# A change to a kernel

A Trainium2 kernel in raw Bass. Each change is traced through the code before it is run; then its result is given, and at the end why.

## The inputs

From the reference program:

~~~python
D_MODEL = 1024
BATCH = 1
SEQ = 256
DEPTH = 2
N_HEADS = 16
HEAD_DIM = D_MODEL // N_HEADS
ROPE_THETA = 10000.0
NORM_EPS = 1e-6
PLE_DIM = 256
N_MIXERS = 2
N_MOBA_LAYERS = (DEPTH + 1) // 2
N_NSA_LAYERS = DEPTH // 2
NEG_INF = -1e30
FORCE_SCORE = 1e30
MOBA_BLOCK = 256
MOBA_TOPK = 3
MOBA_Q_CHUNK = 16
MOBA_IN = 4 * D_MODEL
NSA_KV_GROUPS = 4
NSA_HEADS_PER_GROUP = N_HEADS // NSA_KV_GROUPS
NSA_KV_DIM = NSA_KV_GROUPS * HEAD_DIM
NSA_N_BRANCH = 3
CMP_LEN = 32
CMP_STRIDE = 16
CMP_HIDDEN = 4 * HEAD_DIM
SEL_BLOCK = 64
SEL_TOPN = 16
WINDOW = 512
NSA_Q_CHUNK = 64
NSA_IN = D_MODEL + 2 * NSA_N_BRANCH * NSA_KV_DIM + NSA_N_BRANCH * N_HEADS + D_MODEL
DEPTH_2 = 1
CHUNK = 64
MIX_WIDTH = D_MODEL
LRU_WIDTH = MIX_WIDTH // 2
LRU_BLOCKS = 8
LRU_BLOCK = LRU_WIDTH // LRU_BLOCKS
CONV_WIDTH = 4
LRU_C = 8.0
ATT_WIDTH = MIX_WIDTH - LRU_WIDTH
ATT_HEADS = 8
ATT_HEAD_DIM = ATT_WIDTH // ATT_HEADS
LEFT_CHUNKS = 8
BAND_CHUNKS = LEFT_CHUNKS + 1
REL_CLIP = 128
MEM_LEN = 256
def setup_inputs(seed=0):
    out = dict(first_inputs(seed))
    for name, value in second_inputs(seed + 1).items():
        if name != "x":
            out[name + "_2"] = value
    return out
def setup_inputs(seed=0):
    import zlib
    import numpy as np
    out = dict(_drawn_inputs(seed))
    spreads = {}
    factors = {'norm_gain': 6.655,
     'moba_q_gain': 8.0,
     'moba_k_gain': 8.0,
     'nsa_q_gain': 8.0,
     'nsa_k_gain': 8.0,
     'ple_gate_gain': 64.0,
     'gate_a_b_2': 64.0,
     'gate_x_b_2': 64.0,
     'norm_grp_a_2': 30.632,
     'norm_grp_b_2': 32.336,
     'norm_cross_2': 8.0,
     'norm_mem_2': 8.0,
     'norm_ffn_2': 28.376,
     'norm_final_2': 7.966,
     'norm_mix_2': 8.0,
     'conv_b_2': 8.0,
     'expert_u_2': 2.77}
    for name, (base, spread) in spreads.items():
        noise = np.random.default_rng([zlib.crc32(name.encode()), seed]).standard_normal(out[name].shape)
        drawn = base * np.exp(spread * noise) if base else spread * noise
        out[name] = __import__('jax').numpy.asarray(drawn.astype(out[name].dtype))
    for name, factor in factors.items():
        out[name] = (out[name] * factor).astype(out[name].dtype)
    return out
~~~

## The kernel

This version passes the check below. Parts that the changes do not touch are left out, as marked.

~~~python
import numpy as np
import concourse.bass as bass
from concourse import mybir
from contextlib import ExitStack
FP32 = mybir.dt.float32
F32R = mybir.dt.float32r
U32 = mybir.dt.uint32
ALU = mybir.AluOpType
ACT = mybir.ActivationFunctionType
AX = mybir.AxisListType
P = 128
T = 256
TT = T // P
D = 1024
KT = D // P
CW = 512
HEADS, HD = 16, 64
GROUPS = 4
EPS = 1e-6
NEG = -1e30
UC = CW // 2
UNIT = KT * UC
RING = 4
NCMP, CMP_LEN, CMP_STRIDE = 15, 32, 16
N_KEYS = 128
# ... lines 26 to 33 left out
SCALE = HD ** -0.5
MEM_HEADS, MEM_HD = 4, 256
STREAM = (["moba_in"] * 8 + ["moba_out"] * 2 + ["ple0"] * 2 + ["nsa_in"] * 7 + ["cmp"] * 2 + ["nsa_out"] * 2
# ... lines 37 to 39 left out
CMP_AT = STREAM.index("cmp") - 2
ORDER = list(range(CMP_AT)) + [CMP_AT + 2, CMP_AT + 3, CMP_AT, CMP_AT + 1] + list(range(CMP_AT + 4, NCHUNK))
RUN = [STREAM[c] if c not in (CMP_AT, CMP_AT + 1) else "nsa_z" for c in ORDER]
SPLIT_UNITS = [u for u in range(2 * NCHUNK) if RUN[u // 2] != "cmp"]
def split_before(u):
# ... lines 45 to 56 stand in the diff
        out[name] = (at, at + w)
        at += w
    return out, at
KEEP, NKEEP = columns(ident=128, iota=128, iota16=16)
TAB, NTAB = columns(cos=2 * 64, sin=2 * 64, cmp_cos=64, cmp_sin=64, causal=256, zeros=256,
                    cmp_mask=2 * 4 * 128, chunk_mask=256, half=2)
NORMS = ["norm0", "ple_gain0", "norm1", "ple_gain1", "mix", "grp", "mem", "cross", "ffn"]
SML, NSML = columns(**{n: 8 for n in NORMS}, moba_q=64, moba_k=64, nsa_q=64, nsa_k1=64, nsa_k2=64, nsa_k0=64,
                    conv_w=16, conv_b=4, gate_a_b=4, gate_x_b=4, lam=4, pe=32, pT=2 * 2 * 256)
FRT, NFRT = columns(bias=8 * 256, wp=2 * 2048, w2=256, glw=8 * 48, bd=2 * 4 * 128)
def build(nc, x_d, mem_d, keep_d, tab_d, sml_d, frt_d, final_d, w_d, sk_d, ex_d, out_d):
    ctx = ExitStack()
    with ctx:
        def sb(name, shape, dt=FP32):
            return ctx.enter_context(nc.sbuf_tensor(name, shape, dt))
        def sem(name):
            return ctx.enter_context(nc.semaphore(name))
        arena = sb("arena", [P, N_KEYS * T])
        raw = sb("raw", [P, 2, UNIT])
        whi = sb("whi", [P, 2, UNIT], F32R)
        wlo = sb("wlo", [P, 2, UNIT], F32R)
        hThi = sb("hThi", [P, KT, T], F32R)
        hTlo = sb("hTlo", [P, KT, T], F32R)
# ... lines 80 to 91 left out
        R = arena[:, base:base + 8192]
        rows = R.rearrange("p (t n) -> p t n", t=TT)
        QT = arena[:, base + 8192:base + 10240].rearrange("p (b t) -> p b t", t=T)
        KTb = arena[:, base + 10240:base + 12288].rearrange("p (b t) -> p b t", t=T)
        OR = arena[:, base + 12288:base + 14336].rearrange("p (t n) -> p t n", t=TT)
        S = arena[:, base + 14336:base + 16384]
        at_tab = base + 16384
# ... lines 99 to 101 left out
        hT = S.rearrange("p (k t) -> p k t", k=KT)
# ... lines 103 to 105 left out
        def tb(name, r=TAB, t=tab):
            return t[:, r[name][0]:r[name][1]]
        def sm(name):
            return tb(name, SML, sml)
        def fr(name):
            return frt[:, FRT[name][0]:FRT[name][1]]
        ident = tb("ident", KEEP, keep)
        half_of = tb("half")
# ... lines 114 to 121 left out
        bias = fr("bias").rearrange("p (h n) -> p h n", h=8)
        ss, var, root, rinv, tmp = (sc8[:, 16 * i:16 * i + 16] for i in range(5))
        mx = sc8[:, 80:84]
        sums = sc8[:, 84:96]
        rsum = sc8[:, 192:196]
        x_scale = sc8[:, 196:198]
# ... lines 128 to 133 stand in the diff
        sq = [S[:, 1024 * i:1024 * i + 1024].rearrange("p (t n) -> p t n", t=TT) for i in range(2)]
        bank = [ctx.enter_context(nc.psum_tensor(f"bank{i}", [P, 512], FP32)) for i in range(8)]
        w_loaded = [sem(f"w_loaded{i}") for i in range(RING)]
        x_loaded, tab_loaded, frt_loaded, mem_loaded = sem("x_loaded"), sem("tab_loaded"), sem("frt_loaded"), sem("mem_loaded")
        sk_loaded, final_loaded = sem("sk_loaded"), sem("final_loaded")
        hi_ready, lo_ready = sem("hi_ready"), sem("lo_ready")
        hThi_ready = sem("hThi_ready")
        piece_rows, part_squares = sem("piece_rows"), sem("part_squares")
        piece_done, silu_ready, hT_kept = sem("piece_done"), sem("silu_ready"), sem("hT_kept")
        piece_hi = [sem(f"piece_hi{u}") for u in range(4)]
        piece_lo = [sem(f"piece_lo{u}") for u in range(4)]
# ... lines 145 to 150 left out
        proj_done, takenA, takenV = sem("proj_done"), sem("takenA"), sem("takenV")
        rows_ready, tr_done, tr_taken = sem("rows_ready"), sem("tr_done"), sem("tr_taken")
        ss_ready, var_ready, root_ready = sem("ss_ready"), sem("var_ready"), sem("root_ready")
        scale_ready = sem("scale_ready")
        s_done, m_ready, p_ready, pt_done, pt_ready, o_done, o_taken = (
            sem(n) for n in ("s_done", "m_ready", "p_ready", "pt_done", "pt_ready", "o_done", "o_taken"))
        ple_done, ple_taken = sem("ple_done"), sem("ple_taken")
        z_ready, gl_done, gl_exp = sem("z_ready"), sem("gl_done"), sem("gl_exp")
        hid_gelu, hidT_done, hidT_ready, cmp_done = (sem(n) for n in ("hid_gelu", "hidT_done", "hidT_ready", "cmp_done"))
        cmp_ready = sem("cmp_ready")
        sq_ready, roped, turn_loaded = sem("sq_ready"), sem("roped"), sem("turn_loaded")
        dup_done, dup_taken = sem("dup_done"), sem("dup_taken")
# ... lines 163 to 168 stand in the diff
        hot_ready, wt_done, wt_taken = sem("hot_ready"), sem("wt_done"), sem("wt_taken")
        aex_loaded = [sem(f"aex_loaded{i}") for i in range(4)]
        auhi_ready, aulo_ready, aa_done, aa_gelu = (sem(n) for n in ("auhi_ready", "aulo_ready", "aa_done", "aa_gelu"))
        wm_taken = sem("wm_taken")
        a_done, a_gelu, g_ready, v_done = sem("a_done"), sem("a_gelu"), sem("g_ready"), sem("v_done")
        out_ready, out_stored = sem("out_ready"), sem("out_stored")
# ... lines 175 to 195 left out
        def groups_nsa():
            for g in range(GROUPS):
                a = g // 2
                for r in range(4):
                    h = 4 * g + r
                    for t in range(TT):
# ... lines 202 to 205 left out
                        for br, col in ((1, 1792), (2, 2304)):
                            jobs.append(dict(q=q, k=[keys(g % 2, 2 * (br - 1) + a, odd_nsa, nk)], nk=nk,
                                             mask=tb("causal")[:, 256 - nk:256], scale=SCALE,
                                             v=[rows[:, kb, col + HD * g:col + HD * g + HD] for kb in range(t + 1)]))
# ... lines 210 to 217 stand in the diff
                        b = h // 2
                        jobs.append(dict(q=[QT[:, b, P * t:P * t + P]], k=[keys(h % 2, b, odd_mix, nk)], nk=nk,
                                         mask=bias[:, h, 256 - nk:256], scale=SCALE,
# ... lines 221 to 223 left out
        def groups_mem():
            for h0 in range(0, MEM_HEADS, 2):
                for t in range(TT):
                    jobs = [dict(q=[QT[:, 2 * h + k, P * t:P * t + P] for k in range(2)],
                                 k=[KTb[:, 2 * h + k, :] for k in range(2)], nk=T, mask=tb("zeros"),
                                 scale=MEM_HD ** -0.5,
# ... lines 230 to 232 left out
        PHASES, FIRST_JOB, n_groups, n_jobs = [], [], 0, 0
# ... lines 234 to 248 left out
        def destinations(c):
# ... lines 250 to 252 left out
            if s in ("moba_in", "nsa_in"):
# ... lines 254 to 258 left out
                return [rows[:, t, at:at + CW] for t in range(TT)]
            if s == "mix_in":
# ... lines 261 to 267 stand in the diff
                return [vmem[:, t, CW * i:CW * i + CW] for t in range(TT)]
            if s in ("mem_k", "mem_q", "query"):
                dst = {"mem_k": KTb, "mem_q": QT, "query": QP}[s]
# ... lines 271 to 276 left out
        ROPED = [first_of("moba_in") + i for i in range(4)] + [first_of("nsa_in") + i for i in range(1, 5)]
        ROPE_COLS = [512] * 6 + [256] * 2
# ... lines 279 to 282 left out
        xpad = R[:, 0:4 * 260].rearrange("p (b t) -> p b t", b=4)
        xc = R[:, 1056:2080].rearrange("p (b t) -> p b t", b=4)
        gg = R[:, 2080:3104].rearrange("p (b t) -> p b t", b=4)
        ix = R[:, 3104:4128].rearrange("p (b t) -> p b t", b=4)
        low, high = ([bank[i + b // 2][:, T * (b % 2):T * (b % 2) + T] for b in range(4)] for i in (4, 6))
# ... lines 288 to 293 stand in the diff
        QP = R[:, 0:4096].rearrange("p (b t) -> p b t", b=16)
        SCR = R[:, 4096:8192].rearrange("p (t b n) -> p t b n", t=TT, b=16)
# ... lines 296 to 315 left out
        def tr_rows(src, out, gain):
            for t in range(TT):
                for h in range(2):
                    yield dict(blocks=[src[:, t, P * (4 * h + b):P * (4 * h + b) + P] for b in range(4)],
                               at=(slice(None), slice(4 * h, 4 * h + 4), slice(P * t, P * t + P)),
                               out=out[:, 4 * h:4 * h + 4, P * t:P * t + P],
                               gain=None if gain is None else sm(gain)[:, 4 * h:4 * h + 4], rows=t + 1)
# ... lines 323 to 331 left out
        def tr_nsa_k():
            for t in range(TT):
                odd = rows[:, :, 1024:1536].rearrange("p a (b q) -> p a b q", b=2)[:, :, :, P * t:P * t + P]
                yield dict(blocks=[rows[:, t, c:c + P] for c in (1536, 1664, 2048, 2176)],
                           out=KTb[:, 0:4, P * t:P * t + P], gain=None, rows=1, odd=odd)
# ... lines 337 to 368 stand in the diff
                        gain=None if gain is None else sm(gain)[:, 2 * u:2 * u + 2])
        def pieces_before(name):
# ... lines 371 to 377 stand in the diff
        def units_before(name):
            return 2 * first_of(FEEDS[name])
# ... lines 380 to 386 left out
        def tr_all(name):
            return tr_base(name)[0] + len(TR[NAMES.index(name)][1])
# ... lines 389 to 405 left out
        def _(sp_):
# ... lines 407 to 409 left out
            def load(u):
                if u >= RING:
                    if u - RING in SPLIT_UNITS:
                        sp_.wait_ge(lo_ready, split_before(u - RING) + 1)
                    else:
                        sp_.wait_ge(proj_done, u - RING + 1)
                sp_.dma_start(slots[u % RING], w_d[2 * ORDER[u // 2] + u % 2]).then_inc(w_loaded[u % RING], 16)
            for u in range(RING):
                load(u)
            sp_.dma_start(tab, tab_d).then_inc(turn_loaded, 16)
            for u in range(RING, 2 * NCHUNK):
# ... lines 421 to 429 stand in the diff
                load(u)
            for i in range(NA):
                if i < 2:
                    sp_.wait_ge(lo_ready, len(SPLIT_UNITS) - 3)
                elif i < 4:
                    sp_.wait_ge(lo_ready, len(SPLIT_UNITS) - 2)
# ... lines 436 to 480 left out
        def _(pe):
            mm = nc.tensor.matmul
            def transposes(name, some=slice(None)):
                groups, signals = tr_base(name)
                for i, g in list(enumerate(TR[NAMES.index(name)][1]))[some]:
                    n = groups + i
                    pe.wait_ge(rows_ready, signals + g["rows"])
                    if n >= 2:
                        pe.wait_ge(tr_taken, n - 1)
                    for b, src in enumerate(g["blocks"]):
                        last = nc.tensor.transpose(bank[4 + n % 2][:, P * b:P * b + P], src, ident)
                    last.then_inc(tr_done, 1)
# ... lines 493 to 497 left out
                        last = nc.tensor.transpose(p["bank"][:, T * b + P * t:T * b + P * t + P],
                                                   p["src"][:, t, P * k:P * k + P], ident)
# ... lines 500 to 542 left out
            def project(c, between=None, pieces=None, inner=None):
# ... lines 544 to 548 left out
                for half in range(2):
# ... lines 550 to 555 left out
                    if c in UNITWISE:
                        unit_by_tokens(c, half, inner if half == 1 else None)
                        continue
# ... lines 559 to 569 stand in the diff
                            pe.wait_ge(hTlo_dve, parts_all(stage[0]) // 2)
                            stage[0] = None
# ... lines 572 to 585 left out
            def activations(name):
                pe.wait_ge(hThi_ready, parts_all(name))
                stage[0] = name
# ... lines 589 to 616 left out
            def four_pieces(name, rows_done):
                pe.wait_ge(piece_rows, rows_done)
                for u in range(4):
                    piece(name, u)
# ... lines 621 to 695 left out
            def last_added(name, following):
                pe.wait_ge(takenV, taken_before(first_of(name) + 2, "V"))
                piece(following, 3)
            def last_ple(layer, following):
                pe.wait_ge(ple_taken, 4 * layer + 4)
                piece(following, 3)
# ... lines 702 to 753 left out
            pe.wait_ge(tr_taken, tr_all("cmp_k"))
            pe.wait_ge(cmp_ready, 1)
# ... lines 756 to 766 stand in the diff
            for g in range(2):
                if g == 1:
                    pe.wait_ge(u_ready, 1)
                for b in range(4):
# ... lines 771 to 786 stand in the diff
            project(c + 2)
            project(c + 3, lambda: four_pieces("cross", 4))
            project(c + 4, pieces=("cross", None))
            project(c + 5)
            pe.wait_ge(takenA, taken_before(first_of("mem_o"), "A"))
# ... lines 792 to 911 left out
                        G.tensor_tensor(hTlo[g["at"]], hT[g["at"]], hThi[g["at"]], ALU.subtract).then_inc(hTlo_pool, 1)
# ... lines 913 to 944 left out
        def _(act):
            A = nc.scalar.activation
            count = [0, 0, 0]
            def step(ins):
                count[0] += 1
                ins.then_inc(achain, 1)
                act.wait_ge(achain, count[0])
            def roots(n):
                count[1] += 1
                act.wait_ge(var_ready, count[1])
                A(root[:, 0:n], var[:, 0:n], ACT.Sqrt).then_inc(root_ready, 1)
            def squares(src, width, parts=1, scratch=S):
                for t in range(TT):
                    for q in range(parts):
                        last = A(scratch[:, 0:width], src[:, t, width * q:width * q + width], ACT.Square,
                                 accum_out=ss[:, parts * t + q:parts * t + q + 1])
                        if not (t == TT - 1 and q == parts - 1):
                            step(last)
                last.then_inc(ss_ready, 1)
            def split():
                if count[2] == len(SPLIT_UNITS):
                    return
                u = SPLIT_UNITS[count[2]]
                count[2] += 1
                act.wait_ge(w_loaded[u % RING], 16 * (u // RING + 1))
                if count[2] > 2:
                    act.wait_ge(proj_done, SPLIT_UNITS[count[2] - 3] + 1)
                A(whi[:, u % 2, :], slots[u % RING], ACT.Copy).then_inc(hi_ready, 1)
            def split_on(c):
                split()
                split()
            def take(c, func=ACT.Copy, scale=1.0, split_first=True):
                if c not in ACROSS and split_first:
                    split_on(c)
                for j, dst in enumerate(destinations(c)):
                    if c in ACROSS:
                        split()
                    act.wait_ge(proj_done, 2 * c + (j + 1 if c in ACROSS and c not in CROSSED else 2))
                    src = bank[2 * (c % 2) + j][:, :]
                    if c in ROPED:
                        n = ROPED.index(c)
                        if n >= 2 and j == 0:
                            act.wait_ge(roped, n - 1)
                        A(sq[n % 2][:, j, 0:ROPE_COLS[n]], src[:, 0:ROPE_COLS[n]], ACT.Square,
                          scale=scale[:, j:j + 1]).then_inc(sq_ready, 1)
                    if c == first_of("nsa_in"):
# ... lines 991 to 1001 stand in the diff
                act.wait_ge(proj_done, units_before(name))
                if p["gain"] is None:
                    A(hThi[:, p["at"]], p["out"], ACT.Copy).then_inc(piece_hi[u], 1)
# ... lines 1005 to 1008 left out
            def take_ple(layer, following):
                c = first_of(f"ple{layer}")
                take(c, ACT.Tanh, x_scale2)
                for half in range(2):
                    act.wait_ge(proj_done, 2 * c + 3 + half)
                    for t in range(TT):
                        last = A(rows[:, t, CW + UC * half:CW + UC * half + UC],
                                 bank[2 * ((c + 1) % 2) + half][:, UC * t:UC * t + UC], ACT.Tanh, scale=x_scale2[:, t:t + 1])
                    last.then_inc(takenA, 1)
                    if half == 0:
                        split()
                if following:
                    piece_hi_act(following, 1)
                    piece_hi_act(following, 2)
                split()
# ... lines 1024 to 1032 left out
            def last_gates(phase, i):
                if i == 5:
                    split()
                if phase == 0 and i in (2, 8, 14, 20):
                    at = 256 * ((i - 2) // 6)
                    A(rows[:, :, 1024 + at:1280 + at], rows[:, :, 3072 + at:3328 + at], ACT.Tanh, scale=0.5).then_inc(z_ready, 1)
# ... lines 1039 to 1041 left out
                    if i == 16:
                        last.then_inc(z_ready, 1)
# ... lines 1044 to 1049 stand in the diff
                        if n >= 2:
                            act.wait_ge(o_done, n - 1)
                        A(PTsb[n % 2][:, 0:j["nk"] // P, :],
                          bank[4 + n % 2][:, 0:j["nk"]].rearrange("p (b q) -> p b q", q=P), ACT.Copy).then_inc(pt_ready, 1)
                    if phase < 2:
                        last_gates(phase, i)
                    if i < len(jobs):
# ... lines 1057 to 1060 left out
                        A(Psb[n % 3][:, 0:j["nk"]], Msb[n % 3][:, 0:j["nk"]], ACT.Exp, bias=mx[:, n % 4:n % 4 + 1],
                          scale=-1.0, accum_out=sum_of(j)).then_inc(p_ready, 1)
# ... lines 1063 to 1116 left out
            act.wait_ge(takenA, taken_before(first_of("nsa_out"), "A"))
            attention(1)
            split_added("nsa_out", "ple1")
            act.wait_ge(takenV, taken_before(first_of("ple1"), "V"))
# ... lines 1121 to 1134 stand in the diff
                for b in range(4):
# ... lines 1136 to 1163 stand in the diff
            split()
            act.wait_ge(takenV, taken_before(first_of("mem_k"), "V"))
# ... lines 1166 to 1296 left out
        def _(dve):
            V = nc.vector
            count = [0, 0]
            def step(ins):
# ... lines 1301 to 1309 stand in the diff
                step(V.tensor_tensor(tmp[:, 0:n], tmp[:, 0:n], var[:, 0:n], ALU.mult))
                step(V.tensor_scalar(tmp[:, 0:n], tmp[:, 0:n], -0.5, 1.5, ALU.mult, ALU.add))
                step(V.tensor_tensor(rinv[:, 0:n], rinv[:, 0:n], tmp[:, 0:n], ALU.mult))
            squared = [0]
            def row_norm(src, dst, width, parts, signal=rows_ready):
                squared[0] += 1
                dve.wait_ge(ss_ready, squared[0])
                rsqrt(TT * parts, 1.0 / width)
                for t in range(TT):
                    for q in range(parts):
                        at = slice(width * q, width * q + width)
                        last = V.tensor_scalar(dst[:, t, at], src[:, t, at], rinv[:, parts * t + q:parts * t + q + 1],
                                               None, ALU.mult)
                    last.then_inc(signal, 1)
            def row_scale(factor):
                squared[0] += 1
                dve.wait_ge(ss_ready, squared[0])
                rsqrt(TT, 1.0 / D)
                V.tensor_copy(x_scale, rinv[:, 0:TT])
                V.tensor_scalar(x_scale2, rinv[:, 0:TT], factor, None, ALU.mult).then_inc(scale_ready, 1)
# ... lines 1330 to 1348 left out
                        V.tensor_copy(hThi[g["at"]], hT[g["at"]]).then_inc(hThi_ready, 1)
# ... lines 1350 to 1353 left out
                        V.tensor_tensor(hTlo[g["at"]], hT[g["at"]], hThi[g["at"]], ALU.subtract).then_inc(hTlo_dve, 1)
# ... lines 1355 to 1404 left out
                    V.tensor_copy(hThi[:, p["at"]], p["out"]).then_inc(piece_hi[u], 1)
                else:
                    V.tensor_tensor(hThi[:, p["at"]], p["out"], p["gain"].unsqueeze(2).to_broadcast([P, 2, T]),
                                    ALU.mult).then_inc(piece_hi[u], 1)
# ... lines 1409 to 1412 left out
                    V.tensor_tensor(hTlo[:, p["at"]], p["out"], hThi[:, p["at"]], ALU.subtract).then_inc(piece_lo[u], 1)
# ... lines 1414 to 1451 left out
            def attention(phase, name=None):
# ... lines 1453 to 1464 left out
                for i in range(len(jobs) + 5):
# ... lines 1466 to 1493 left out
                    if second:
                        j, gates, factor, total, o, weighted = second
                        dve.wait_ge(o_done, n0 + i - 3)
                        V.tensor_tensor(j["group"]["out"] if gates is None else weighted, o,
                                        factor.unsqueeze(2).to_broadcast(list(o.shape)), ALU.mult).then_inc(o_taken, 1)
                    if third and third[1] is not None:
                        j, gates, factor, total, o, weighted = third
                        dve.wait_ge(o_taken, j["number"] + 1)
# ... lines 1502 to 1507 stand in the diff
                    silu(phase, 3)
# ... lines 1509 to 1524 left out
            def add_chunk(c, i):
                dve.wait_ge(proj_done, 2 * c + 2)
                for t in range(TT):
                    at = slice(CW * i, CW * i + CW)
                    V.tensor_tensor(x[:, t, at], x[:, t, at], bank[2 * (c % 2) + t][:, :], ALU.add).then_inc(takenV, 1)
# ... lines 1530 to 1537 left out
            def ple(layer, following=None):
                c = first_of(f"ple{layer}")
                def combine(n, b, g, to):
                    dve.wait_ge(ple_done, 4 * layer + n + 1)
                    dve.wait_ge(takenA, taken_before(c, "A") + n + 1)
                    step(V.scalar_tensor_tensor(b, g, 1.0, b, ALU.add, ALU.mult))
                    V.scalar_tensor_tensor(to, b, 0.5, to, ALU.mult, ALU.add).then_inc(ple_taken, 1)
                for t in range(TT):
                    combine(t, bank[6 + t][:, :], rows[:, t, 0:CW], x[:, t, 0:CW])
                for half in range(2):
                    at = slice(CW + UC * half, CW + UC * half + UC)
                    if half == 1 and following:
                        piece_hi_dve(following, 0)
                    combine(2 + half, bank[6 + half][:, :].rearrange("p (t n) -> p t n", t=TT), rows[:, :, at], x[:, :, at])
                if following:
                    piece_lo_dve(following, 0)
                    piece_hi_dve(following, 3)
# ... lines 1555 to 1560 stand in the diff
            take_transposed("norm0")
            row_scale(1.0)
# ... lines 1563 to 1594 left out
                V.tensor_tensor(hT[:, p["at"]], p["out"], p["gain"].unsqueeze(2).to_broadcast([P, 2, T]),
                                ALU.mult).then_inc(hT_kept, 1)
# ... lines 1597 to 1639 left out
            dve.sem_inc(cmp_ready, 1)
            dve.sem_inc(rows_ready, 1)
            take_transposed("nsa_k")
            take_transposed("cmp_k")
# ... lines 1644 to 1660 stand in the diff
            step(last)
            for j in range(3):
                for b in range(4):
                    last = V.scalar_tensor_tensor(xc[:, b, :] if j == 2 else low[b], xpad[:, b, j:j + T], cw[:, b, j:j + 1],
                                                  low[b], ALU.mult, ALU.add)
# ... lines 1666 to 1675 stand in the diff
            last.then_inc(ix_ready, 1)
            dve.wait_ge(ix_ready, 1)
# ... lines 1678 to 1686 left out
                last = V.tensor_tensor_scan(high[b], low[b], ix[:, b, :], 0.0, ALU.mult, ALU.add)
            step(last)
# ... lines 1689 to 1703 stand in the diff
            rest_of_pieces("mem")
            dve.wait_ge(takenV, taken_before(c + 2, "V"))
# ... lines 1706 to 1895 left out
        to, at = (kept, KEEP[name]) if name in KEEP else (tab, TAB[name])
        to[:, at[0]:at[1]] = np.asarray(a, np.float32).reshape(P, -1)
    put("ident", np.eye(P))
    half = HD // 2
# ... lines 1900 to 1949 left out
    gains = dict(norm0=f["norm_gain"][0], ple_gain0=f["ple_gate_gain"][0], norm1=f["norm_gain"][1],
                 ple_gain1=f["ple_gate_gain"][1], mix=f["norm_mix_2"][0],
                 grp=np.concatenate([f["norm_grp_a_2"][0], f["norm_grp_b_2"][0]]), mem=f["norm_mem_2"][0],
                 cross=f["norm_cross_2"][0], ffn=f["norm_ffn_2"][0])
# ... lines 1954 to 1992 left out
~~~

## The check

Each version is built for the chip and then run in the instruction-level simulator with its race detector on. The run must end, and the outputs must be finite and agree with the reference within bounds. A version can fail by a data race, a semaphore race, a deadlock, NaN or inf, wrong values, a read of memory that it has not written, or a refusal by the build. The simulator fills memory that was never written with NaN and refuses most reads of bytes that still belong to an earlier tile. The race detector takes semaphore waits and drains, with what follows from them, as order. Queue order serves between TensorE's matmuls and transposes, except in the row-tile case below; on another engine it does not order a compute instruction's write after an earlier compute instruction's read, whatever the distance. It also counts as data races, when nothing orders them, two engines on one PSUM bank and 32-partition quadrant, reads included; two matmuls from different row tiles of one tiling mode into one bank and quadrant; and two Pool instructions in which different Q7 cores both read or both write the same 16 partitions, the cores being counted from each operand's start partition. A wait on an engine's compute instruction covers its earlier compute instructions. Most reads of SBUF or PSUM bytes last written under another tensor's name are refused, padding included.

## Change 1, to the kernel above

~~~diff
--- before.py
+++ after.py
@@ -45,12 +45,14 @@
     return sum(1 for s in SPLIT_UNITS if s < u)
 def first_of(name):
     return RUN.index(name)
-TAKER = ["V" if s in ("moba_out", "nsa_out", "mix_out", "mem_o") else "-" if s == "cmp" else "A" for s in RUN]
+SCALED = [first_of("mix_in") + i for i in (0, 2, 3)]
+TAKER = ["V" if s in ("moba_out", "nsa_out", "mix_out", "mem_o") or c in SCALED else "-" if s == "cmp" else "A"
+         for c, s in enumerate(RUN)]
 def taken_before(c, who):
     return 2 * sum(1 for s in TAKER[:max(c, 0)] if s == who)
-PIECES = ["moba_o", "ple0", "norm1", "nsa_o", "ple1", "mem", "cross", "mem_o", "ffn"]
+PIECES = ["moba_o", "ple0", "norm1", "nsa_o", "ple1", "mix", "mem", "cross", "mem_o", "ffn"]
 UNITWISE = {first_of(s) + 1 for s in ("moba_out", "ple0", "nsa_out", "ple1", "mem_o")}
-CROSSED = {first_of(s) for s in ("mem_k", "mem_q", "query")}
+CROSSED = {first_of(s) for s in ("mix_in", "mem_k", "mem_q", "query")}
 def columns(**widths):
     at, out = 0, {}
     for name, w in widths.items():
@@ -128,6 +130,10 @@
         x_scale2 = sc8[:, 198:200]
         gl = sc8[:, 96:192].rearrange("p (t n) -> p t n", t=TT)
         sp = arena[:, at_tab + NTAB + NSML + NFRT:at_tab + NTAB + NSML + NFRT + 24].rearrange("p (a b) -> p a b", b=4)
+        spare = at_tab + NTAB + NSML + NFRT + 24
+        ones = arena[:, spare:spare + P]
+        diag = [arena[:, spare + P + P * t:spare + 2 * P + P * t] for t in range(TT)]
+        scale_row = arena[:, spare + 3 * P:spare + 3 * P + T]
         cosg = gact[:, 0, 0:64]
         sing = gact[:, 0, 64:128]
         turn_tab = [gact[:, i, :].rearrange("p (t d) -> p t d", t=TT) for i in range(2)]
@@ -163,6 +169,10 @@
         lam_a, lam_v, xc_ready, ri_done, ri_exp, u_ready, t_ready, y_ready = (
             sem(n) for n in ("lam_a", "lam_v", "xc_ready", "ri_done", "ri_exp", "u_ready", "t_ready", "y_ready"))
         bias_ready, ix_ready, a_ready = sem("bias_ready"), sem("ix_ready"), sem("a_ready")
+        ones_ready, diag_ready, row_done, gg_scaled = sem("ones_ready"), sem("diag_ready"), sem("row_done"), sem("gg_scaled")
+        ysq_ready, ysum_done, y_scale, yn_ready, y_hi, y_lo = (
+            sem(n) for n in ("ysq_ready", "ysum_done", "y_scale", "yn_ready", "y_hi", "y_lo"))
+        half_rows, half_tr, half_hi, half_lo = sem("half_rows"), sem("half_tr"), sem("half_hi"), sem("half_lo")
         sc_done, top_ready, g_exp = sem("sc_done"), sem("top_ready"), sem("g_exp")
         half_done, half_out = sem("half_done"), sem("half_out")
         head_half = sem("head_half")
@@ -210,8 +220,8 @@
                         yield group(jobs, OR[:, t, HD * h:HD * h + HD], gl[:, t, 3 * h:3 * h + 3])
         vmix = arena[:, base + 11264:base + 12288].rearrange("p (t n) -> p t n", t=TT)
         def groups_chunk():
-            for h0 in range(0, 8, 4):
-                for t in range(TT):
+            for t in range(TT):
+                for h0 in range(0, 8, 4):
                     nk = P * (t + 1)
                     jobs = []
                     for h in range(h0, h0 + 4):
@@ -261,7 +271,7 @@
                 if i == 4:
                     return [vmix[:, t, :] for t in range(TT)]
                 if i == 0:
-                    return [xpad[:, 2 * j:2 * j + 2, 3:259] for j in range(2)]
+                    return [xpad[:, j:j + 3:2, 3:259] for j in range(2)]
                 dst = {1: gg, 2: QT, 3: KTb}[i]
                 return [dst[:, 2 * j:2 * j + 2, :] for j in range(2)]
             if s == "mem_v":
@@ -288,6 +298,8 @@
         low2, high2 = ([bank[i + j][:, :].rearrange("p (b t) -> p b t", b=2) for j in range(2)] for i in (4, 6))
         la = R[:, 5152:6176].rearrange("p (b t) -> p b t", b=4)
         lb = R[:, 6176:7200].rearrange("p (b t) -> p b t", b=4)
+        MEM = R[:, 2080:4128].rearrange("p (t n) -> p t n", t=TT)
+        gsq = R[:, 4128:4640]
         iota_ps = bank[4][:, 0:P]
         wbank = bank[5:8]
         kept_w = [xw[:, 3 * T + 4 * NA * i:3 * T + 4 * NA * i + 4 * NA].rearrange("p (n t) -> p n t", t=4) for i in range(3)]
@@ -337,32 +349,25 @@
         def tr_cmp_k():
             yield dict(blocks=[cmp_rows[:, 128:256]], out=KTb[:, 4:5, 0:P], gain=None, rows=1,
                        odd=odd_nsa[4][:, 0:P].unsqueeze(1))
-        def tr_y():
-            for t in range(TT):
-                yield dict(blocks=[la[:, b, P * t:P * t + P] for b in range(4)],
-                           out=OR[:, t, 0:512].rearrange("p (b n) -> p b n", b=4), gain=None, rows=1)
         def tr_sel(t):
             yield dict(blocks=[SEL[:, s, :] for s in range(3)], out=idxT[:, :, P * t:P * t + P], gain=None, rows=1)
         def parts_before(name):
             return sum(len(g) for n, g, _ in TR[:NAMES.index(name)] if n in SPLIT)
         def parts_all(name):
             return parts_before(name) + len(TR[NAMES.index(name)][1])
-        SPLIT = dict(norm0="moba_in", mix="mix_in", grp="mix_out")
+        SPLIT = dict(norm0="moba_in")
         TR = [("norm0", list(tr_rows(x, hT, "norm0")), 2),
               ("moba_q", list(tr_rows(rows, QT, None)), 2),
               ("moba_k", list(tr_moba_k()), 2),
               ("nsa_q", list(tr_nsa_q()), 1),
               ("nsa_k", list(tr_nsa_k()), 1),
               ("cmp_k", list(tr_cmp_k()), 1),
-              ("mix", list(tr_rows(OR, hT, "mix")), 2),
-              ("y", list(tr_y()), 1),
-              ("grp", list(tr_rows(OR, hT, "grp")), 2),
               ("sel0", list(tr_sel(0)), 1),
               ("sel1", list(tr_sel(1)), 1)]
         NAMES = [n for n, _, _ in TR]
         def piece_of(name, u):
             src, gain = {"moba_o": (OR, None), "nsa_o": (OR, None), "ple0": (x, "ple_gain0"), "norm1": (x, "norm1"),
-                         "ple1": (x, "ple_gain1"), "mem": (OR, "mem"), "cross": (OR, "cross"), "mem_o": (OR, None),
+                         "ple1": (x, "ple_gain1"), "mix": (x, "mix"), "mem": (MEM, "mem"), "cross": (OR, "cross"), "mem_o": (OR, None),
                          "ffn": (OR, "ffn")}[name]
             b = bank[{"moba_o": (0, 0, 0, 4), "nsa_o": (0, 0, 0, 4), "mem_o": (6, 7, 4, 5)}.get(name, (4, 5, 6, 7))[u]]
             return dict(src=src, bank=b, out=b[:, :].rearrange("p (b q) -> p b q", b=2), at=slice(2 * u, 2 * u + 2),
@@ -371,7 +376,7 @@
             return 4 * PIECES.index(name)
         def nth(name):
             return PIECES.index(name) + 1
-        FEEDS = dict(moba_o="moba_out", ple0="ple0", norm1="nsa_in", nsa_o="nsa_out", ple1="ple1", mem="mem_k",
+        FEEDS = dict(moba_o="moba_out", ple0="ple0", norm1="nsa_in", nsa_o="nsa_out", ple1="ple1", mix="mix_in", mem="mem_k",
                      cross="mem_q", mem_o="mem_o", ffn="query")
         LAST_JOB = {(3, 0): 3, (3, 1): 3}
         rinv_ps = bank[2 * ((first_of("mem_o") + 1) % 2)][:, 0:TT]
@@ -421,9 +426,8 @@
                 if u == RING + 4:
                     sp_.dma_start(frt, frt_d).then_inc(frt_loaded, 16)
                 if u == 2 * first_of("mem_k"):
-                    sp_.wait_ge(tr_done, tr_all("grp"))
                     sp_.wait_ge(y_ready, 1)
-                    sp_.dma_start(OR, mem_d).then_inc(mem_loaded, 16)
+                    sp_.dma_start(MEM, mem_d).then_inc(mem_loaded, 16)
                 if u == 2 * first_of("query"):
                     sp_.wait_ge(o_done, FIRST_JOB[3] + len(PHASES[3]))
                     sp_.dma_start(subk.rearrange("p b n -> p (b n)"), sk_d).then_inc(sk_loaded, 16)
@@ -559,11 +563,13 @@
                     pe.wait_ge(hi_ready, split_before(u) + 1)
                     wh, wl = (w[:, half, :].rearrange("p (k n) -> p k n", k=KT) for w in (whi, wlo))
                     parts = ((wh, hThi), (wl, hThi), (wh, hTlo))
+                    if c == first_of("mix_out") + 1:
+                        parts = ((wh, hThi), (wh, hTlo), (wl, hThi))
                     order = ([(i, j) for j in range(2) for i in range(3)] if c in ACROSS
                              else [(i, j) for i in range(3) for j in range(2)])
                     for i, j in order:
                         w, h = parts[i]
-                        if i == 1 and j == 0:
+                        if w is wl and j == 0:
                             pe.wait_ge(lo_ready, split_before(u) + 1)
                         if i == 2 and stage[0] is not None:
                             pe.wait_ge(hTlo_pool, parts_all(stage[0]) // 2)
@@ -756,11 +762,17 @@
             attention(1, "nsa_o")
             pe.wait_ge(o_taken, PHASES[1][-1]["number"] + 1)
             added("nsa_out", "ple1", lambda: last_gated(1, "nsa_o"))
-            ple(1, lambda: last_added("nsa_out", "ple1"))
-            transposes("mix")
-            activations("mix")
+            ple(1, lambda: last_added("nsa_out", "ple1"), "mix")
+            def row_of_scales(n, b):
+                pe.wait_ge(diag_ready, n)
+                for t in range(TT):
+                    last = mm(b[:, P * t:P * t + P], ones, diag[t], start=True, stop=True)
+                last.then_inc(row_done, 1)
             c = first_of("mix_in")
-            project(c)
+            project(c, pieces=("mix", lambda: last_ple(1, "mix")))
+            pe.wait_ge(piece_lo[2], nth("mix"))
+            pe.wait_ge(ones_ready, 1)
+            row_of_scales(1, bank[6])
             project(c + 1)
             pe.wait_ge(xc_ready, 1)
             pe.wait_ge(ple_taken, 8)
@@ -771,16 +783,53 @@
                     last = mm(high[b], bd[:, g, b, :], xc[:, b, :], start=True, stop=True)
                 last.then_inc(ri_done, 1)
                 project(c + 2 + g)
-            project(c + 4)
-            transposes("y")
+            def sums_of_y():
+                pe.wait_ge(ysq_ready, 1)
+                for t in range(TT):
+                    for b in range(4):
+                        last = mm(bank[4][:, t:t + 1], lb[:, b, P * t:P * t + P], ones[:, 0:1], start=(b == 0), stop=(b == 3))
+                last.then_inc(ysum_done, 1)
+            project(c + 4, sums_of_y)
+            pe.wait_ge(takenV, taken_before(c + 4, "V"))
+            row_of_scales(2, bank[0])
             pe.wait_ge(takenA, taken_before(first_of("mix_out"), "A"))
             pe.wait_ge(bias_ready, 1)
             attention(2)
-            transposes("grp")
-            activations("grp")
+            def by_halves(c):
+                wh, wl = ([w[:, u, :].rearrange("p (k n) -> p k n", k=KT) for u in range(2)] for w in (whi, wlo))
+                def part(j, u, ks):
+                    for i, (w, h) in enumerate(((wh, hThi), (wl, hThi), (wh, hTlo))):
+                        for k in ks:
+                            last = mm(bank[(0, 1, 4, 5)[2 * j + u]][:, 0:UC], h[:, k, P * j:P * j + P], w[u][:, k, :],
+                                      start=(i == 0 and k == 0), stop=(i == 2 and k == KT - 1))
+                    return last
+                def heads(t):
+                    pe.wait_ge(half_rows, t + 1)
+                    for b in range(4):
+                        last = nc.tensor.transpose(bank[6 + t][:, P * b:P * b + P], OR[:, t, CW + P * b:CW + P * b + P], ident)
+                    last.then_inc(half_tr, 1)
+                def attended(j, u):
+                    pe.wait_ge(half_hi, j + 1)
+                    pe.wait_ge(half_lo, j + 1)
+                    return part(j, u, range(4, KT))
+                pe.wait_ge(y_lo, 1)
+                pe.wait_ge(lo_ready, split_before(2 * c) + 2)
+                pe.wait_ge(pt_ready, FIRST_JOB[2] + len(PHASES[2]))
+                for j in range(2):
+                    for u in range(2):
+                        part(j, u, range(4))
+                heads(0)
+                attended(0, 0)
+                heads(1)
+                attended(1, 0).then_inc(proj_done, 1)
+                attended(0, 1)
+                attended(1, 1).then_inc(proj_done, 1)
             c = first_of("mix_out")
-            project(c)
-            project(c + 1, lambda: four_pieces("mem", 2))
+            by_halves(c)
+            def memory():
+                pe.wait_ge(takenV, taken_before(first_of("mix_out") + 1, "V"))
+                four_pieces("mem", 2)
+            project(c + 1, memory)
             c = first_of("mem_k")
             project(c, pieces=("mem", None))
             project(c + 1)
@@ -991,11 +1040,7 @@
                         src = src.rearrange("p (g d) -> p g d", d=HD).unsqueeze(2).to_broadcast([P, 8, 2, HD])
                     if c in ACROSS:
                         src = src.rearrange("p (b t) -> p b t", b=2)
-                    if c == first_of("mix_in") + 3:
-                        A(dst, src, func, scale=half_of[:, 0:1])
-                        A(QT[:, 4 + 2 * j:6 + 2 * j, :], src, func, scale=half_of[:, 1:2]).then_inc(takenA, 1)
-                    else:
-                        A(dst, src, func, scale=scale if isinstance(scale, float) else scale[:, j:j + 1]).then_inc(takenA, 1)
+                    A(dst, src, func, scale=scale if isinstance(scale, float) else scale[:, j:j + 1]).then_inc(takenA, 1)
             def piece_hi_act(name, u):
                 p = piece_of(name, u)
                 act.wait_ge(piece_done, pieces_before(name) + u + 1)
@@ -1044,6 +1089,14 @@
             def attention(phase):
                 jobs, n0 = PHASES[phase], FIRST_JOB[phase]
                 for i in range(len(jobs) + 3):
+                    if phase == 2 and i == 5:
+                        split()
+                    if phase == 2 and i == 6:
+                        act.wait_ge(yn_ready, 1)
+                        A(hThi[:, 0:4, :], la, ACT.Copy).then_inc(y_hi, 1)
+                    if phase == 2 and i == 14:
+                        act.wait_ge(o_taken, PHASES[2][7]["number"] + 1)
+                        A(gsq, OR[:, 0, CW:D], ACT.Square, accum_out=ss[:, 0:1])
                     if i >= 3:
                         j, n = jobs[i - 3], n0 + i - 3
                         act.wait_ge(pt_done, n + 1)
@@ -1121,14 +1174,23 @@
             squares(x, D, scratch=OR[:, 0])
             roots(2)
             act.wait_ge(scale_ready, 4)
-            take_ple(1, None)
+            take_ple(1, "mix")
             act.wait_ge(ple_taken, 8)
-            squares(x, D)
+            squares(x, D, scratch=OR[:, 0])
             roots(2)
+            def diagonals():
+                for t in range(TT):
+                    last = A(diag[t], ident, ACT.Copy, scale=rinv[:, t:t + 1])
+                last.then_inc(diag_ready, 1)
+            act.wait_ge(scale_ready, 5)
+            diagonals()
             c = first_of("mix_in")
-            act.wait_ge(turn_loaded, 16)
-            take(c)
-            take(c + 1, ACT.Gelu_apprx_tanh)
+            split_on(c)
+            for j in range(2):
+                split()
+                act.wait_ge(gg_scaled, j + 1)
+                A(gg[:, 2 * j:2 * j + 2, :], bank[2 * ((c + 1) % 2) + j][:, :].rearrange("p (b t) -> p b t", b=2),
+                  ACT.Gelu_apprx_tanh).then_inc(takenA, 1)
             act.wait_ge(lam_v, 3)
             def gate(g):
                 act.wait_ge(ri_done, g + 1)
@@ -1136,28 +1198,38 @@
                     last = A(high[b], high[b], ACT.Tanh, scale=0.5, bias=sp[:, 4 + g, b:b + 1])
                 last.then_inc(ri_exp, 1)
             gate(0)
-            take(c + 2)
-            gate(1)
             act.wait_ge(u_ready, 1)
             A(lb, la, ACT.Tanh).then_inc(t_ready, 1)
             for j in range(2):
                 last = A(low2[j], la[:, 2 * j:2 * j + 2, :], ACT.Exp, scale=-2.0)
             last.then_inc(a_ready, 1)
-            take(c + 3)
+            split()
+            gate(1)
+            split()
             act.wait_ge(ix_ready, 1)
             act.wait_ge(t_ready, 1)
             for j in range(2):
                 last = A(high2[j], lb[:, 2 * j:2 * j + 2, :], ACT.Sqrt)
             last.then_inc(t_ready, 1)
-            take(c + 4)
+            split()
+            act.wait_ge(y_ready, 1)
+            A(lb, la, ACT.Square).then_inc(ysq_ready, 1)
+            split()
+            split()
+            roots(2)
+            act.wait_ge(y_scale, 1)
+            diagonals()
+            A(sums[:, 8:10], x_scale, ACT.Exp, scale=-1.0)
+            take(c + 4, scale=x_scale, split_first=False)
             attention(2)
-            act.wait_ge(y_ready, 1)
-            squares(OR, 512, 2)
-            roots(4)
+            A(root[:, 4:6], rinv[:, 0:2], ACT.Sqrt)
+            act.wait_ge(o_taken, PHASES[2][-1]["number"] + 1)
+            A(gsq, OR[:, 1, CW:D], ACT.Square, accum_out=ss[:, 1:2]).then_inc(ss_ready, 1)
+            roots(2)
+            act.wait_ge(mem_loaded, 16)
+            squares(MEM, D)
+            roots(2)
             split_on(first_of("mix_out"))
-            act.wait_ge(mem_loaded, 16)
-            squares(OR, D)
-            roots(2)
             split()
             piece_hi_act("mem", 0)
             piece_hi_act("mem", 2)
@@ -1301,9 +1373,9 @@
                 count[0] += 1
                 ins.then_inc(vchain, 1)
                 dve.wait_ge(vchain, count[0])
-            def rsqrt(n, inv):
+            def rsqrt(n, inv, of=ss):
                 count[1] += 1
-                V.tensor_scalar(var[:, 0:n], ss[:, 0:n], inv, EPS, ALU.mult, ALU.add).then_inc(var_ready, 1)
+                V.tensor_scalar(var[:, 0:n], of[:, 0:n], inv, EPS, ALU.mult, ALU.add).then_inc(var_ready, 1)
                 dve.wait_ge(root_ready, count[1])
                 step(V.reciprocal(rinv[:, 0:n], root[:, 0:n]))
                 step(V.tensor_tensor(tmp[:, 0:n], rinv[:, 0:n], rinv[:, 0:n], ALU.mult))
@@ -1502,6 +1574,16 @@
                         issue(V.tensor_reduce(j["group"]["out"], weighted.rearrange("p j d -> p d j"), AX.X, ALU.add))
                     if name is not None:
                         gated_piece(phase, name, i)
+                    if phase == 2 and i in (2, 3):
+                        dve.wait_ge(row_done, 2)
+                        for b in (2 * i - 4, 2 * i - 3):
+                            last = V.scalar_tensor_tensor(la[:, b, :], la[:, b, :], sm("grp")[:, b:b + 1], bank[0][:, 0:T],
+                                                          ALU.mult, ALU.mult)
+                        if i == 3:
+                            last.then_inc(yn_ready, 1)
+                    if phase == 2 and i == 9:
+                        dve.wait_ge(y_hi, 1)
+                        V.tensor_tensor(hTlo[:, 0:4, :], la, hThi[:, 0:4, :], ALU.subtract).then_inc(y_lo, 1)
                 dve.wait_ge(o_taken, jobs[-1]["number"] + 1)
                 dve.wait_ge(vchain, count[0])
                 if phase < 2:
@@ -1555,6 +1637,7 @@
                     for u in range(1, 4):
                         piece_lo_dve(following, u)
                 dve.wait_ge(ple_taken, 4 * layer + 4)
+            V.memset(ones, 1.0).then_inc(ones_ready, 1)
             dve.wait_ge(x_loaded, 16)
             dve.wait_ge(tab_loaded, 32)
             dve.sem_inc(rows_ready, 2)
@@ -1644,17 +1727,27 @@
             attention(1, "nsa_o")
             add_by_units("nsa_out", "ple1")
             row_scale(0.5)
-            ple(1)
-            row_norm(x, OR, D, 1)
-            take_transposed("mix")
-            dve.wait_ge(frt_loaded, 16)
-            last = V.scalar_tensor_tensor(bias, bias, 1.0 / SCALE, tb("chunk_mask").unsqueeze(1).to_broadcast([P, 8, 256]),
-                                          ALU.mult, ALU.add)
-            last.then_inc(bias_ready, 1)
-            dve.wait_ge(bias_ready, 1)
-            step(V.memset(xpad[:, :, 0:3], 0.0))
+            ple(1, "mix")
+            V.memset(xpad[:, :, 0:3], 0.0)
+            row_scale(1.0)
             c = first_of("mix_in")
-            dve.wait_ge(takenA, taken_before(c + 1, "A"))
+            scales = scale_row.unsqueeze(1).to_broadcast([P, 2, T])
+            def projected(c, j):
+                dve.wait_ge(proj_done, 2 * c + (2 if c in CROSSED else j + 1))
+                return bank[2 * (c % 2) + j][:, :].rearrange("p (b t) -> p b t", b=2)
+            def take_scaled(c):
+                for j, dst in enumerate(destinations(c)):
+                    src = projected(c, j)
+                    if c == first_of("mix_in") + 3:
+                        V.scalar_tensor_tensor(dst, src, half_of[:, 0:1], scales, ALU.mult, ALU.mult)
+                        V.scalar_tensor_tensor(QT[:, 4 + 2 * j:6 + 2 * j, :], src, half_of[:, 1:2], scales,
+                                               ALU.mult, ALU.mult).then_inc(takenV, 1)
+                    else:
+                        V.tensor_tensor(dst, src, scales, ALU.mult).then_inc(takenV, 1)
+            dve.wait_ge(row_done, 1)
+            step(V.tensor_copy(scale_row, bank[6][:, 0:T]))
+            take_scaled(c)
+            dve.wait_ge(takenV, taken_before(c + 1, "V"))
             cw = sm("conv_w").rearrange("p (b j) -> p b j", b=4)
             for b in range(4):
                 last = V.tensor_scalar(low[b], xpad[:, b, 3:259], cw[:, b, 3:4], sm("conv_b")[:, b:b + 1], ALU.mult, ALU.add)
@@ -1666,10 +1759,17 @@
                     if j < 2 and b == 3:
                         step(last)
             last.then_inc(xc_ready, 1)
+            for j in range(2):
+                z = projected(c + 1, j)
+                V.tensor_tensor(z, z, scales, ALU.mult).then_inc(gg_scaled, 1)
+            dve.wait_ge(frt_loaded, 16)
+            V.scalar_tensor_tensor(bias, bias, 1.0 / SCALE, tb("chunk_mask").unsqueeze(1).to_broadcast([P, 8, 256]),
+                                   ALU.mult, ALU.add).then_inc(bias_ready, 1)
             dve.wait_ge(ri_exp, 1)
             for b in range(4):
                 last = V.tensor_scalar(la[:, b, :], high[b], sp[:, 1, b:b + 1], sp[:, 1, b:b + 1], ALU.mult, ALU.add)
             last.then_inc(u_ready, 1)
+            take_scaled(c + 2)
             dve.wait_ge(ri_exp, 2)
             for j in range(2):
                 last = V.scalar_tensor_tensor(ix[:, 2 * j:2 * j + 2], high2[j], 1.0, xc[:, 2 * j:2 * j + 2], ALU.add, ALU.mult)
@@ -1689,15 +1789,34 @@
             dve.wait_ge(takenA, taken_before(c + 2, "A"))
             for j in range(2):
                 last = V.tensor_tensor(la[:, 2 * j:2 * j + 2], high2[j], gg[:, 2 * j:2 * j + 2], ALU.mult)
-            last.then_inc(rows_ready, 1)
-            take_transposed("y")
+            last.then_inc(y_ready, 1)
+            take_scaled(c + 3)
+            dve.wait_ge(ysum_done, 1)
+            rsqrt(2, 1.0 / 512, bank[4])
+            dve.sem_inc(y_scale, 1)
             attention(2)
-            dve.sem_inc(y_ready, 1)
-            row_norm(OR, OR, 512, 2)
-            take_transposed("grp")
-            row_norm(OR, OR, D, 1, piece_rows)
+            attended = OR[:, :, CW:D]
+            row_norm(attended, attended, 512, 1, half_rows)
+            gains = sm("grp")
+            for t in range(TT):
+                tok = slice(P * t, P * t + P)
+                dve.wait_ge(half_tr, t + 1)
+                o = bank[6 + t][:, :].rearrange("p (b q) -> p b q", b=4)
+                V.tensor_tensor(hThi[:, 4:8, tok], o, gains[:, 4:8].unsqueeze(2).to_broadcast([P, 4, P]),
+                                ALU.mult).then_inc(half_hi, 1)
+                dve.wait_ge(half_hi, t + 1)
+                for b in range(4):
+                    last = V.scalar_tensor_tensor(hTlo[:, 4 + b, tok], o[:, b], gains[:, 4 + b:5 + b], hThi[:, 4 + b, tok],
+                                                  ALU.mult, ALU.subtract)
+                last.then_inc(half_lo, 1)
+            row_norm(MEM, MEM, D, 1, piece_rows)
             c = first_of("mix_out")
-            add_chunk(c, 0)
+            dve.wait_ge(proj_done, 2 * c + 2)
+            for t in range(TT):
+                for half in range(2):
+                    at = slice(UC * half, UC * half + UC)
+                    last = V.tensor_tensor(x[:, t, at], x[:, t, at], bank[(0, 1, 4, 5)[2 * t + half]][:, 0:UC], ALU.add)
+                last.then_inc(takenV, 1)
             piece_hi_dve("mem", 1)
             piece_hi_dve("mem", 3)
             add_chunk(c + 1, 1)
~~~

### Trace

1. Hunks in order:
 - TAKER gives mix_in 0, 2, 3 to V. PIECES gains "mix"; CROSSED gains mix_in 0.
 - ones, diag and scale_row are placed in the arena's tail, with new semaphores.
 - groups_chunk runs t outermost; the xpad destination becomes `j:j + 3:2`.
 - MEM and gsq are views of R. TR loses mix, y and grp.
 - The memory DMA targets MEM after y_ready. mix_out+1 reorders its parts.
 - PE gets row_of_scales, sums_of_y and by_halves.
 - ACT gets diagonals, moved splits and gsq squares. DVE gets take_scaled, the y norm and the half-split writes.

2. Chunk parity. The STREAM lengths 8+2+2+7+2+2 and ple1's 2 put mix_in at c=25. Banks by chunk: 25→2,3; 26→0,1; 27→2,3; 28→0,1; 29→2,3. mix_out is 30 and 31, mem_k 32.

3. Are weight splits conserved? After take_ple, units through 51 are split. New: split_on(c) 52, 53; gelu loop 54, 55; then 56, 57, 58; the pair 59, 60; attention i=5 gives 61; split_on(mix_out) 62, 63. That is twelve, as in the removed takes. Unit 60 waits for proj_done 59, the first half of chunk 29. The new wait between that chunk's halves, `pe.wait_ge(ysq_ready, 1)`, is met by the Square issued before that pair. No cycle here.

4. First row of scales. Bank 6 held piece 2 of "mix"; `pe.wait_ge(piece_lo[2], nth("mix"))` precedes the write. diag_ready comes after scale_ready 5, from row_scale after squares, after ple_taken 8; PE has no later duty in that chain. `ones.T @ diag` puts rinv of token n in column n on every partition. DVE copies it under `step` before xc_ready, and PE rewrites bank 6 (high) only after xc_ready.

5. Does ACT read ident in order? It follows scale_ready, which DVE gives after `dve.wait_ge(tab_loaded, 32)`. The removed turn_loaded wait served half_of on ACT; half_of is now read by DVE, which has long used the same tab for the attention masks. DVE's own wait is in lines left out.

6. frt_loaded moved below xc_ready, so could PE read bd early? PE already uses wp and glw of frt in ple and the gates, far earlier. That wait is not printed, yet no DVE frt_loaded wait in the printed code preceded those reads, so PE must be ordered elsewhere. The removed bias_ready wait on DVE: PE waits bias_ready before attention(2), and DVE reads bias after s_done, so the order follows. The memset of xpad without step is covered by the vchain steps inside row_scale.

7. xpad: crossed bank j holds blocks j and j+2; `j:j + 3:2` gives 0,2 then 1,3. Both wait for proj_done 2c+2. Chunk 26 is scaled in PSUM by DVE bank by bank, ACT reading after gg_scaled j+1. Each added DVE operation has at most one PSUM tensor input.

8. The recurrent chain. u_ready after ri_exp 1; DVE takes chunk 27 before ri_exp 2. Project 27 follows ri_done 1 on PE and needs 54 and 55, both split before gate(0). gate(1) needs ri_done 2, which needs u_ready and project 27. Every edge points forward.
 ACT rewrites lb with Square after its own Sqrt read: a same-engine write after read. t_ready goes to DVE and y_ready comes back, which orders it.

9. Second row. Bank 4 is free of low after y_ready and ysq_ready; the two column groups run one after the other, so the second start harms nothing. DVE reads bank 4, then var_ready, roots, take(29), takenA, and only then attention's transposes on PE. diag's second write follows row_done 1 through DVE's y_ready. Bank 0 is released by takenV for chunk 28. DVE reads it at i=2,3. Attention's score bank lines are left out; the passing code places moba_o and nsa_o pieces in bank 0 while attention runs, which suggests scores elsewhere.

10. ACT's dummy Exp into sums[:, 8:10] against later accum_out there: the first score follows takenA, which covers the dummy, so the first attention Exp after m_ready is ordered. root[:, 4:6] is not used by the two-column norms; rinv is rewritten only after the next root_ready.

11. y into hThi and hTlo. ACT waits yn_ready at i=6; DVE gives it at i=3 and waits y_hi at i=9. ACT at i=6 needs nothing DVE does after i=5 or so. hThi's older readers ended: take(29) waited for proj_done. For hTlo, row_done 2 covers project 29.

12. gsq is R 4128:4640, between ix's end and la at 5152. Its old bytes are rows[1] of ple, read by combine before ple_taken 8. With t outermost, jobs 0–7 are t=0, so `PHASES[2][7]["number"] + 1` covers OR[:, 0, CW:D]. The second gsq write follows o_taken of the last job, which follows later pt_ready increments from ACT.

13. MEM is R 2080:4128, over gg and ix. `sp_.wait_ge(y_ready, 1)`: the y product read gg, and the scan of ix was stepped before. The load before it, unit 63, needs only unit 59's split.

14. by_halves: banks 0, 1, 4, 5. y_lo covers bank 0's read; pt_ready of the last job covers bank 1 scores and 4, 5. start falls on i=0, k=0, stop on i=2, k=7. heads(1) needs half_rows 2 only; DVE t=1 waits half_tr 2. Unit 60's increment follows attended(1, 0), past all unit-60 matmuls; DVE waits for both. `memory` waits takenV before pieces take banks 4, 5. Column order `2 * t + half` matches `2*j+u`.

15. Counters: ss_ready, var_ready and root_ready agree (mix, y without ss, attended, memory). rows_ready loses five signals and TR five. Pool's lines for SPLIT parts are left out; the diff leaves them alone, so a stale name there cannot be judged. Space: 16384+2178+1544+7808+24+640 = 28578 columns past base, within 32768 for a base up to 4190; base is not printed.

16. Weighing: no printed line fails. The riskiest new access is by_halves' use of banks 0, 1, 4 and 5, closed by `pe.wait_ge(y_lo, 1)` and the pt_ready wait. What remains open is in unseen lines: tail space and score banks. The forecast is a pass.

Verdict before the run: it passes the check (chance of passing: 77 in 100).

### Result

The version passed the check. It also gave the right result on a Trainium2 chip.

## Why change 1 passed

A near version failed with a data race:

~~~text
PsumBankConflict: PSUM bank conflict (core 0): PE WRITE(bank4) and the earlier DVE READ(bank4) both use PSUM bank 4, partitions 0-31, and nothing orders them: the earlier instruction is DVE instruction #1016 and engine PE is only synchronized with DVE instructions through #1013.
Prior Instruction I-13033 : DVE TensorTensor out=[dt.float32@xw_set+1024:[[2048, 128], [1, 256]]] in=[dt.float32@xw_set+1024:[[2048, 128], [1, 256]], dt.float32@bank4_set:[[512, 128], [1, 256]]] op=AluOpType.add 
[cut]
~~~

From that version to this one:

~~~diff
--- before.py
+++ after.py
@@ -827,5 +827,8 @@
             c = first_of("mix_out")
             by_halves(c)
-            project(c + 1, lambda: four_pieces("mem", 2))
+            def memory():
+                pe.wait_ge(takenV, taken_before(first_of("mix_out") + 1, "V"))
+                four_pieces("mem", 2)
+            project(c + 1, memory)
             c = first_of("mem_k")
             project(c, pieces=("mem", None))
~~~

The easiest place to break is the handover of banks 4 and 5 after `by_halves(c)`. The old mix_out chunk wrote only its own projection banks. The new one puts its second token half in `bank[(0, 1, 4, 5)[2 * j + u]]`, that is, in banks 4 and 5, where pieces 0 and 1 of "mem" are transposed next.

`four_pieces("mem", 2)` waits for `piece_rows`. That is signalled by `row_norm(MEM, MEM, D, 1, piece_rows)`, which DVE issues before it adds the mix_out banks into x. So `piece_rows` cannot cover those adds.

Of the waits printed at this handover, the near version had only this one. Its message names a PE write of bank 4 and a DVE add of 256 columns in and out of `xw_set+1024`, with PE synchronised only through #1013 while the add is #1016. That fits the add for t=1, half=0, after the two t=0 adds, and the PE write is likely piece 0.

Here `memory()` first waits `takenV` to `taken_before(first_of("mix_out") + 1, "V")`. The t=1 increment that reaches it sits on the add that reads bank 5, and a wait on an engine's compute instruction covers its earlier compute instructions, so bank 4's read is covered too. The deciding rule is the check's: two engines on one PSUM bank and quadrant need order. The PSUM skill page says the same of the chip.

The trace in hindsight. The forecast was right. Step 14 decided it: "`memory` waits takenV before pieces take banks 4, 5" is the guard the near version lacked. Step 16 still named other waits, `y_lo` and pt_ready, as closing the riskiest access.

Step 3 is false in "That is twelve, as in the removed takes": the five removed takes made ten splits, and the kept `split_on(first_of("mix_out"))` makes the twelve.

Step 2's ple1 length, step 6's unseen PE wait, step 9's score banks, step 14's bank 1 scores and step 15's Pool lines rested on left-out lines or a guess. The pass settles the doubts of steps 5, 6, 9 and 15 for the simulator, and the chip gave the right result.

To carry over. When a change sends a projection's output to PSUM banks that a following transpose also uses, check that the transpose's wait is signalled after the other engine's last read of those banks, not by an earlier instruction on that engine.
